# A change to a kernel

A Trainium2 kernel in raw Bass. Each change is traced through the code before it is run; then its result is given, and at the end why.

## The inputs

From the reference program:

~~~python
D_MODEL = 1024
BATCH = 1
SEQ = 256
DEPTH = 2
N_MIXERS = 3
CHUNK = 128
Q_BLOCK = 128
NORM_EPS = 1e-6
MEM_TOKENS = 256
MEM_HEADS = 4
MEM_HEAD_DIM = 128
MEM_WIDTH = MEM_HEADS * MEM_HEAD_DIM
GM_GROUPS = 8
GM_GROUP_DIM = 128
GM_WIDTH = GM_GROUPS * GM_GROUP_DIM
MLA_HEADS = 8
MLA_NOPE = 128
MLA_ROPE = 64
MLA_V = 128
MLA_Q_LORA = 768
MLA_KV_LORA = 256
ROPE_THETA = 10000.0
ML_HEADS = 4
ML_DV = 256
ML_DK = 128
CONV_K = 4
FF_DENSE = 2816
N_EXPERTS = 8
TOP_K = 2
FF_EXPERT = 1792
kernel_name = 'hybrid_gmlp_mla_mlstm_memory_moe_trunk'
~~~

The reference program's inputs, by name, type and shape:

~~~text
x: float32 [1, 256, 1024]
mem: float32 [1, 256, 1024]
positions: int32 [1, 256]
attn_norm: float32 [2, 1024]
mem_norm: float32 [2, 1024]
w_mem_kv: float32 [2, 1024, 1024]
ffn_norm: float32 [2, 1024]
final_norm: float32 [1024]
gm_w_in: float32 [1, 1024, 2560]
gm_v_norm: float32 [1, 1024]
gm_w_s: float32 [1, 8, 128, 128]
gm_b_s: float32 [1, 8, 128]
gm_w_out: float32 [1, 1536, 1024]
mla_w_in: float32 [1, 1024, 1600]
mla_q_norm: float32 [1, 768]
mla_w_uq: float32 [1, 768, 1536]
mla_kv_norm: float32 [1, 256]
mla_w_ukv: float32 [1, 256, 2048]
mla_w_out: float32 [1, 1536, 1024]
ml_w_in: float32 [0, 1024, 3592]
ml_conv_w: float32 [0, 4, 1024]
ml_conv_b: float32 [0, 1024]
ml_gate_b: float32 [0, 8]
ml_h_norm: float32 [0, 1024]
ml_w_out: float32 [0, 1536, 1024]
ff_w_gate: float32 [1, 1024, 2816]
ff_w_up: float32 [1, 1024, 2816]
ff_w_down: float32 [1, 2816, 1024]
moe_w_router: float32 [1, 1024, 8]
moe_b_router: float32 [1, 8]
moe_w_gate: float32 [1, 8, 1024, 1792]
moe_w_up: float32 [1, 8, 1024, 1792]
moe_w_down: float32 [1, 8, 1792, 1024]
~~~

## The kernel

This version passes the check below. Parts that the changes do not touch are left out, as marked.

~~~python
import numpy as np
import concourse.bass as bass
from concourse import mybir
from contextlib import ExitStack
F32 = mybir.dt.float32
F32R = mybir.dt.float32r
I32 = mybir.dt.int32
ALU = mybir.AluOpType
ACT = mybir.ActivationFunctionType
AX = mybir.AxisListType
P = 128
D = 1024
SEQ = 256
NT = SEQ // P
KD = D // P
# ... lines 16 to 27 left out
E = 8
FE = 1792
EB = FE // P
ECH = FE // 2
# ... lines 32 to 38 left out
CAT = KD + MH
BLOCKS = 2 * E + 2
PER_T, PER_S = 6, 2
C_CHUNKS = ((0, 384), (384, 352), (736, 352))
OUT_ROWS = (KD, 0, 4)
# ... lines 44 to 55 left out
def build(nc, x, mem, positions, attn_norm, mem_norm, w_mem_kv, ffn_norm, final_norm,
# ... lines 57 to 68 left out
    def add_kv(layer):
        w = w_mem_kv[layer]
        return [add(w, 0, KD, 0, 256), add(w, 0, KD, 256, 256)], add_wide(w, MEMW)
# ... lines 72 to 74 left out
    U_Q0 = [add(w, 0, KD, 2 * GM + c, 256) for c in (0, 256)]
# ... lines 76 to 81 left out
    for h in range(2):
        gu = [(add(ff_w_gate[0], 0, KD, h * FHALF + c * FCH, FCH),
               add(ff_w_up[0], 0, KD, h * FHALF + c * FCH, FCH)) for c in range(4)]
# ... lines 85 to 88 left out
    U_C = [add(w, 0, KD, c0, n) for c0, n in C_CHUNKS]
    U_Q1 = [add(w, 0, KD, QL + KVL + ROPE + c, 256) for c in (0, 256)]
# ... lines 91 to 102 left out
    def pieces_of(j, i):
        blocks = range(7 * j + (4 if i else 0), 7 * j + (7 if i else 4))
        out = []
        for c in sorted({b // 8 for b in blocks}):
            mine = [b for b in blocks if b // 8 == c]
# ... lines 108 to 129 left out
        before = 2 * u if u < U_FINE else 2 * U_FINE + FINE * (u - U_FINE)
# ... lines 131 to 146 left out
    A_OF = numbered(("q0", 2), ("gv0", 1), ("k0", 2), ("v0", 1), ("gv1", 1), ("gu", 2), ("mix", 2),
# ... lines 148 to 160 left out
    A_RT = A_OF["router"]
    A_MOE = A_OF["experts"]
    T_OF = numbered(("x0", 4), ("mem0", 4), ("ws", 2), ("att0", 8), ("u", 4), ("fn0", 4),
# ... lines 164 to 168 left out
    T_FN = [T_OF["fn0"], T_OF["fn1"]]
# ... lines 170 to 174 left out
    S_GATHER = 14
# ... lines 176 to 179 left out
    N_MEM, N_X, N_FN, N_CQ, N_CKV, N_FINAL = (0, 3), (1, 4), (2, 7), 5, 6, 8
# ... lines 181 to 193 left out
    with ctx:
        def sb(name, shape, dt=F32):
            return ctx.enter_context(nc.sbuf_tensor(name, shape, dt))
        def sem(name):
            return ctx.enter_context(nc.semaphore(name))
# ... lines 199 to 225 left out
        rstd = sb("rstd", [P, 9, 2])
# ... lines 227 to 234 left out
        wr = sb("wr", [P, KD, E])
        br = sb("br", [P, E])
        lane = sb("lane", [P, E])
        gcol = sb("gcol", [P, KD])
# ... lines 239 to 241 left out
        ahead = sb("ahead", [P, NT, E])
        rt = sb("rt", [P, 12, NT, E])
# ... lines 244 to 246 left out
        slot_of = sb("slot_of", [P, NT, E])
        slot_last = sb("slot_last", [P, NT])
        gate_last = sb("gate_last", [P, NT])
        gate_row = sb("gate_row", [P, 2, NT])
# ... lines 251 to 254 left out
        A = [[ctx.enter_context(nc.psum_tensor(f"A{p}{t}", [P, 512], F32)) for t in range(2)]
             for p in range(2)]
        T = [ctx.enter_context(nc.psum_tensor(f"T{b}", [P, 512], F32)) for b in range(2)]
        S = [ctx.enter_context(nc.psum_tensor(f"S{b}", [P, 512], F32)) for b in range(2)]
# ... lines 259 to 266 left out
        mixed_done, route_mm, scat_done = sem("mixed_done"), sem("route_mm"), sem("scat_done")
        a_free = [sem(f"a_free{i}") for i in range(2)]
        t_free = [sem(f"t_free{i}") for i in range(2)]
        s_free = [sem(f"s_free{i}") for i in range(2)]
# ... lines 271 to 279 left out
        xn_done = sem("xn_done")
        vss_done, vrs_done, vn_done = sem("vss_done"), sem("vrs_done"), sem("vn_done")
        max_done = sem("max_done")
        exp_done = sem("exp_done")
        prob_done = sem("prob_done")
        rope_ang, rope_cs, rope_done = sem("rope_ang"), sem("rope_cs"), sem("rope_done")
        kr_copied = sem("kr_copied")
        c_ready = sem("c_ready")
        rt_exp = sem("rt_exp")
        mask_done, route_done = sem("mask_done"), sem("route_done")
        sel_done, sel_turned, selT_set = sem("sel_done"), sem("sel_turned"), sem("selT_set")
        zero_set, zero_in, row_to_set = sem("zero_set"), sem("zero_in"), sem("row_to_set")
        tile_out, half_summed, rstd_0, gcol_in = (sem("tile_out"), sem("half_summed"), sem("rstd_0"),
                                                  sem("gcol_in"))
        router_set, ahead_set = sem("router_set"), sem("ahead_set")
        row_mm = sem("row_mm")
        rows_ready, xg_in, xrow_in = sem("rows_ready"), sem("xg_in"), sem("xrow_in")
# ... lines 297 to 305 stand in the diff
        dve_step = sem("dve_step")
        out_done = sem("out_done")
        block = ctx.enter_context(nc.Block())
        xTv = [a[:, :].rearrange("p (k s) -> p k s", s=SEQ) for a in xT]
        wkv = [a[:, 0:FB * SEQ].rearrange("p (k s) -> p k s", s=SEQ) for a in wk]
        xg = [a[:, 0:KD * P] for a in xT]
        hT = [a[:, KD * P:KD * P + EB * P] for a in xT]
        xs = [a[:, 0:NT * D].rearrange("p (t d) -> p t d", t=NT) for a in wk]
        ys = [a[:, NT * D:NT * D + D] for a in wk]
        xrow, yrow = R1[:, 0:D], R1[:, D:2 * D]
        xn = R1[:, :].rearrange("p (t d) -> p t d", t=NT)
        gu = xn
        lat = xn
        memt = R2[:, :].rearrange("p (t d) -> p t d", t=NT)
        gv = memt
        qn = R2[:, :].rearrange("p (h s) -> p h s", h=HEADS)
        xnT = R2[:, :].rearrange("p (k s) -> p k s", k=KD)
# ... lines 323 to 334 left out
        PPT = R1[:, 1024:2048].rearrange("p (a b) -> p a b", a=2)
        iota = R3[:, 3072:3072 + P]
        xfirst = R3[:, 2 * ECH:2 * ECH + D]
        sel_end = kr[:, 0].rearrange("p t s -> p (t s)")
        rows_n = R2[:, :].rearrange("p (t d) -> p t d", t=NT)
        y_from = [[R2[:, 0:D], R2[:, D:2 * D]], [R3[:, 2 * ECH:2 * ECH + D], GB1[:, :]]]
        qr = GB1[:, :].rearrange("p (t h r) -> p t h r", t=NT, h=HEADS)
        qrT = GB2[:, :].rearrange("p (i s) -> p i s", i=4)
        tmp = R3[:, 3072:4096].rearrange("p (i t h r) -> p i t h r", i=4, t=NT, h=4)
        gained, out_last = R2[:, 0:512], R2[:, 512:D]
        junk, junk_v, junk_end = R3[:, 3072:4096], R3[:, 2048:3072], R1[:, D:2 * D]
        mem_heads = [Heads(MEM_GROUPS, S_MEM[i], T_OF[f"att{i}"], last, KD, mv)
                     for i, last in enumerate((T_OF["att0"] + 7, T_OF["att1 last"]))]
        lat_heads = Heads(LAT_GROUPS, S_LAT, T_OF["lat"], T_OF["lat"] + 11, 0, lv)
        def piece(ring, slots, u, i):
            at = (u % slots) * UNIT
            return ring[:, at + bounds(u)[i]:at + bounds(u)[i + 1]]
# ... lines 352 to 357 stand in the diff
        @block.sync
        def _(sp):
            def load(u, src):
                k, n = shape_of(u)
                at = (u % RAW) * UNIT
                if u >= RAW:
                    sp.wait_ge(lo_done, n_pieces(u - RAW + 1))
                dst = raw[:, at:at + k * n]
                if u in (U_QR, *U_UQ):
                    dst = dst.rearrange("p (k h c) -> p k h c", k=k, h=src.shape[2])
                    for kk in range(k):
                        done = raw_full if kk == k - 1 else blocks_in
                        sp.dma_start(dst[:, kk], src[:, kk]).then_inc(done[u % RAW], 16)
                else:
                    sp.dma_start(dst.rearrange("p (k n) -> p k n", n=n), src
                                 ).then_inc(raw_full[u % RAW], 16)
            sp.dma_start(GB2[0:1, :], attn_norm[0:1, :]).then_inc(gb2_first, 16)
# ... lines 375 to 395 left out
            def expert_loads(e, ve):
                for j in range(MU):
# ... lines 398 to 413 left out
                    if j == 5:
                        for b in range(2):
                            sp.wait_ge(s_free[b], ve + S_MOE // 2 + 1)
# ... lines 417 to 423 left out
            with sp.Fori(0, E) as e:
                expert_loads(e, e)
            sp.wait_ge(route_done, 1)
            rounds = sp.value_load(nround[0:1, 0:1], min_val=E, max_val=2 * E)
            with sp.If(rounds > E):
                with sp.Fori(0, E) as e:
                    expert_loads(e, e + E)
# ... lines 431 to 440 left out
        def _(pe):
            def a_job(j):
                if j >= 2:
                    pe.wait_ge(a_free[j % 2], 2 * (j // 2))
                return A[j % 2]
# ... lines 446 to 449 left out
            def s_job(j):
                if j >= 2:
                    pe.wait_ge(s_free[j % 2], j // 2)
                return S[j % 2]
# ... lines 454 to 487 left out
            def heads_T(u, j, acts, late=(), between=None):
                bank = a_job(j)[0]
# ... lines 490 to 495 left out
            def transposes(j, blocks):
                bank = t_job(j)
                for i, b in enumerate(blocks):
                    last = nc.tensor.transpose(bank[:, i * P:(i + 1) * P], b, ident[:, :])
                last.then_inc(t_done, 1)
            def transposed(*jobs):
                for j in jobs:
                    pe.wait_ge(t_free[j % 2], 2 * (j // 2 + 1))
# ... lines 504 to 541 left out
            def out_projection(layer, stages, inside, count=6):
                pair = [None, None]
                for i in range(count):
                    r, c = i // 2, i % 2
                    stages[i]()
                    if r == 0:
                        pair[c] = a_job(A_OUT[layer] + c)
# ... lines 549 to 554 left out
            for half in range(2):
                nc.tensor.matmul(A[1][half][:, :], ones[0:1, :], GB2[0:1, half * 512:(half + 1) * 512],
# ... lines 557 to 566 left out
            pair = a_job(A_Q[0])
            for kk in range(KD):
# ... lines 569 to 573 left out
                for i in range(2):
                    last = three(pair[i][:, 0:SEQ], (part(hi, 0, kk, i * P, P), part(lo, 0, kk, i * P, P)),
                                 [a[:, kk, :] for a in xTv], kk == 0, kk == KD - 1)
            last.then_inc(used, 1)
            heads_T(U_Q0[1], A_Q[0] + 1, xTv)
            pair = a_job(A_GV[0])
# ... lines 580 to 590 left out
            pair = a_job(A_V[0])
# ... lines 592 to 597 left out
            pair = a_job(A_GV[1])
# ... lines 599 to 603 left out
            pair = a_job(A_GU)
# ... lines 605 to 608 left out
            def mix(j):
                pair = a_job(A_MIX + j)
# ... lines 611 to 615 left out
            pair = a_job(A_GU + 1)
# ... lines 617 to 626 left out
            out_projection(0, (lambda: transposed(att.t_out(2), att.t_out(3)), lambda: gated_T(1),
                               lambda: transposed(T_U, T_U + 1), nothing,
                               lambda: transposed(T_U + 2, T_U + 3), nothing),
                           {0: {2: lambda: mix(1)}, 5: {2: lambda: half_T(xn, "fn0", T_FN[0], 0)}})
            def turn_fn(t):
                pe.wait_ge(xn_done, XN_OF["fn0"] + 2 + t + 1)
                transposes(T_FN[0] + 2 + t, [xn[:, t, (4 + i) * P:(5 + i) * P] for i in range(4)])
            def first_gate(u, pair):
                beside = {(0, 0, 0): lambda: transposed(T_FN[0]),
                          (0, 1, 0): lambda: transposed(T_FN[0] + 1),
                          (0, 1, 2): lambda: turn_fn(0),
                          (1, 0, 4): lambda: (turn_fn(1), transposed(T_FN[0] + 2)),
                          (1, 1, 4): lambda: transposed(T_FN[0] + 3)}
                for half in range(2):
                    for t in range(NT):
                        for kk in range(4 * half, 4 * half + 4):
# ... lines 643 to 646 left out
                            last = three(pair[t][:, 0:FCH], [a[:, kk, t * P:(t + 1) * P] for a in xTv],
                                         (part(hi, u, kk, 0, FCH), part(lo, u, kk, 0, FCH)),
                                         kk == 0, kk == KD - 1)
                last.then_inc(used, 1)
            for hf in range(2):
# ... lines 652 to 659 left out
                for c in range(4):
                    if hf == 0 and c == 0:
                        first_gate(gu_units[c][0], a_job(j0))
                    else:
                        project(gu_units[c][0], a_job(j0 + 2 * c), xTv)
# ... lines 665 to 668 left out
                    project(gu_units[c][1], a_job(j0 + 2 * c + 1), xTv)
                transposed(tj, tj + 1, tj + 2, tj + 3)
                pairs = []
                for i in range(4):
                    second, c = divmod(i, 2)
                    if not second:
                        pairs.append(a_job(j0 + 8 + c))
# ... lines 676 to 688 left out
            pair = a_job(A_V[1])
# ... lines 690 to 694 left out
            for i in range(3):
                project(U_C[i], a_job(A_C + i), wkv,
# ... lines 697 to 707 left out
            project(U_QR, a_job(A_UQ), xTv, before={4: lambda: transposed(T_C + 2, T_C + 3)})
# ... lines 709 to 711 left out
            for i in range(2):
                u, pair = U_UQ[i], a_job(A_UQ + 1 + i)
# ... lines 714 to 720 left out
            kvT = [a[:, QL // P:KD, :] for a in xTv]
            def keys_values(i):
                u, pair = U_UKV[i], a_job(A_UKV + 2 * i)
                for hh in range(4):
                    project_T(u, pair[hh // 2][:, (hh % 2) * SEQ:(hh % 2 + 1) * SEQ], kvT, hh * 256, hh == 0)
                pair = a_job(A_UKV + 2 * i + 1)
# ... lines 727 to 750 left out
            def rows_8():
                attend(att, 0, lat_scores)
                transposed(mem_heads[1].t_out(2), mem_heads[1].t_out(3))
            def rows_0():
                attend(att, 3, lat_scores)
                transposed(att.t_out(0), att.t_out(1))
            def rows_4():
                attend(att, 6, lat_scores)
                transposed(att.t_out(3))
            out_projection(1, (rows_8, nothing, rows_0, nothing),
                           {0: {3: lambda: attend(att, 1, lat_scores)}, 1: {2: stage_2},
                            2: {2: lambda: transposed(att.t_out(2)),
                                3: lambda: attend(att, 4, lat_scores)},
                            3: {2: lambda: attend(att, 5, lat_scores)}}, 4)
            def turn_h(t, half):
                j = A_OUT[1] + half
# ... lines 767 to 781 stand in the diff
                    nc.tensor.matmul(bank[:, :], rows[:, 0:P], rows[:, 0:512], start=True, stop=True)
            rows_4()
# ... lines 784 to 791 stand in the diff
                    for kk in range(4):
                        if (t, c, kk) in beside:
                            beside[t, c, kk]()
                        if t == 0:
                            split_ready(u, kk)
# ... lines 797 to 807 stand in the diff
            nc.tensor.matmul(pair[0][:, 0:E], tris[:, :], mask[:, 0, :], start=True, stop=True)
            nc.tensor.matmul(pair[1][:, 0:E], ones[:, :], mask[:, 0, :], start=True, stop=False)
            spin(5, S[1])
            pe.wait_ge(mask_done, 2)
            nc.tensor.matmul(pair[1][:, 0:E], tris[:, :], mask[:, 1, :], start=False, stop=True
                             ).then_inc(route_mm, 1)
            for t in range(NT):
                last = nc.tensor.matmul(total, ones[:, :], mask[:, t, :], start=t == 0, stop=t == NT - 1)
            last.then_inc(route_mm, 1)
            spin(3, S[1])
            for b in range(2):
                bank, cols = s_job(S_GATHER + b), slice(b * 512, (b + 1) * 512)
                for n, (src, t) in enumerate(((xs[0], 0), (xs[0], 1), (xs[1], 0), (xs[1], 1))):
                    if b == 0 and n < 2:
                        pe.wait_ge(xs_hi, t + 1)
                        pe.wait_ge(sel_done, t + 1)
                    if n == 2 and b == 0:
# ... lines 825 to 831 left out
            rounds = pe.value_load(nround[0:1, 0:1], min_val=E, max_val=2 * E)
            for b in range(2):
                pe.wait_ge(s_free[(S_GATHER + b) % 2], S_GATHER // 2 + 1)
                transposes(T_MOE + b, [xfirst[:, (4 * b + i) * P:(4 * b + i + 1) * P] for i in range(4)])
            spin(2, A[A_RT % 2][1], wk[0])
# ... lines 837 to 845 left out
            def scatter(c):
                pe.wait_ge(y_hi, c + 1)
                pe.wait_ge(y_lo, c + 1)
                for t in range(NT):
                    for n in range(2):
                        last = nc.tensor.matmul(A[c][t][:, :], selT[:, t * P:(t + 1) * P],
# ... lines 852 to 854 left out
            def hidden_expert(ve, c, before=None):
                p, n = ((0, 0), (0, 0), (1, 0), (1, 0), (0, 1), (0, 2), (1, 1))[c]
                pe.wait_ge(a_free[p], emptied_by(p, ve, n))
                for kk in range(KD):
                    if before and kk in before:
                        before[kk]()
                    j, i = divmod(KD * c + kk, 7)
                    u = U_MOE + j
                    split_ready(u, i, ve)
                    last = three(banks[c][:, :], [a[:, kk * P:(kk + 1) * P] for a in xg],
                                 (part(hi, u, i, 0, 512), part(lo, u, i, 0, 512)), kk == 0, kk == KD - 1)
                    if i == 6:
                        last.then_inc(used, 1)
                    elif kk == KD - 1:
# ... lines 869 to 881 left out
            def down(ve, i):
                u, c, second = U_MOE + 8 + i, i // 2, i % 2
                if i == 0:
                    for s in (S_MOE + 2, S_MOE + 3):
                        pe.wait_ge(s_free[s % 2], ve * (PER_S // 2) + s // 2)
# ... lines 887 to 891 left out
                for k, n in products:
# ... lines 893 to 896 left out
                    last = three(S[(S_MOE + n) % 2][:, :], [a[:, kk * P:(kk + 1) * P] for a in hT],
# ... lines 898 to 934 left out
        def _(act):
            def act_copy(out, in_):
                return nc.scalar.activation(out, in_, ACT.Copy)
# ... lines 938 to 966 left out
            def two_heads(u, j, out):
                act.wait_ge(used, u + 1)
                act_copy(out, A[j % 2][0][:, :].rearrange("p (h s) -> p h s", h=2)
                         ).then_inc(a_free[j % 2], 2)
            def attend(a, g, scale_of):
                if g + 1 < a.n:
# ... lines 973 to 977 left out
                    for i in range(len(hs)):
                        last = nc.scalar.activation(PP[:, (g + 1) % 2, i * n:(i + 1) * n],
                                                    S[gg % 2][:, i * n:(i + 1) * n], ACT.Exp,
                                                    bias=nb[:, gg, i:i + 1], scale=scale_of(t),
                                                    accum_out=den[:, gg, i:i + 1])
                    last.then_inc(s_free[gg % 2], 1)
# ... lines 984 to 997 left out
            def scaled(n, t):
                return rstd[:, n, t:t + 1]
# ... lines 1000 to 1009 left out
            for i in range(2):
                act_copy(mq[:, i, :], A[A_Q[0] % 2][i][:, 0:SEQ]).then_inc(a_free[A_Q[0] % 2], 1)
# ... lines 1012 to 1019 left out
            def gelu(u, j, dst, i):
                act.wait_ge(used, u + 1)
                for t in range(NT):
                    nc.scalar.activation(dst[:, t, i * 512:(i + 1) * 512], A[j % 2][t][:, :], ACT.Gelu,
                                         scale=scaled(N_X[0], t)).then_inc(a_free[j % 2], 1)
# ... lines 1025 to 1038 left out
            act_copy(mv[:, 0, :], A[j % 2][0][:, :]).then_inc(a_free[j % 2], 1)
# ... lines 1040 to 1066 left out
            half_hi(T_FN[0], xTv, 0)
            split(c1 + 2, 0, (0,))
            def turned_hi(t):
                t_hi(T_FN[0] + 2 + t, xTv[0][:, 4:8, t * P:(t + 1) * P])
            def row_squares(t):
                n = N_FN[0]
# ... lines 1073 to 1082 left out
            act.wait_ge(rstd_done, N_FN[0] + 1)
            for hf in range(2):
# ... lines 1085 to 1089 left out
                for c in range(4):
# ... lines 1091 to 1096 left out
                    for t in range(NT):
                        nc.scalar.activation(fsilu[:, t, :], A[j % 2][t][:, 0:FCH], ACT.Silu,
                                             scale=scaled(N_FN[0], t)).then_inc(a_free[j % 2], 1)
# ... lines 1100 to 1125 left out
            act_copy(mv[:, 0, :], A[j % 2][0][:, :]).then_inc(a_free[j % 2], 1)
# ... lines 1127 to 1129 left out
            for i, (c0, n) in enumerate(C_CHUNKS):
                j = A_C + i
                act.wait_ge(used, U_C[i] + 1)
                if c0 + n > D:
                    nc.scalar.activation(kraw[:, 0, :], A[j % 2][0][:, D - c0:n], ACT.Copy,
                                         scale=scaled(N_X[1], 0))
                    n = D - c0
                nc.scalar.activation(lat[:, 0, c0:c0 + n], A[j % 2][0][:, 0:n], ACT.Copy,
                                     scale=scaled(N_X[1], 0)).then_inc(a_free[j % 2], 1)
# ... lines 1139 to 1151 left out
            act_copy(qr[:, 0, :, :], A[A_UQ % 2][0][:, :].rearrange("p (h r) -> p h r", h=HEADS)
# ... lines 1153 to 1155 left out
            for i in range(2):
# ... lines 1157 to 1159 left out
                act_copy(qn[:, 4 * i:4 * i + 2, :], A[j % 2][0][:, :].rearrange("p (h s) -> p h s", h=2)
# ... lines 1161 to 1163 left out
            def keys_values(i):
                u, j = U_UKV[i], A_UKV + 2 * i
                act.wait_ge(used, u + 1)
                act_copy(kn[:, 4 * i:4 * i + 2, :], A[j % 2][0][:, :].rearrange("p (h s) -> p h s", h=2)
                         ).then_inc(a_free[j % 2], 1)
                j += 1
                act_copy(lv[:, 0, i * 512:(i + 1) * 512], A[j % 2][0][:, :]).then_inc(a_free[j % 2], 1)
# ... lines 1171 to 1190 left out
            def router_in(t, half):
                j = T_FN[1] + 2 * t + half
                act_copy(xnT[:, 4 * half:4 * half + 4, t * P:(t + 1) * P], t_bank(j)
                         ).then_inc(t_free[j % 2], 2)
            def half_square(t, half):
                j, n = A_OUT[1] + half, N_FN[1]
# ... lines 1197 to 1202 left out
                nc.scalar.activation(junk[:, half * 512:(half + 1) * 512], h[:, t, half * 512:(half + 1) * 512],
                                     ACT.Square, scale=D ** -0.5, accum_out=half_sum[:, t, half:half + 1]
                                     ).then_inc(done, 1)
            def rows_hi(t):
                act.wait_ge(xn_done, XN_OF["fn1"] + 2 * t + 2)
                if t:
                    act.wait_ge(rstd_done, N_FN[1] + 1)
                else:
                    act.wait_ge(rstd_0, 1)
                nc.scalar.activation(xs[0][:, t, :], xn[:, t, :], ACT.Copy, scale=scaled(N_FN[1], t)
# ... lines 1213 to 1227 left out
            for t in range(NT):
                nc.scalar.activation(rows_n[:, t, :], xn[:, t, :], ACT.Copy, scale=scaled(N_FN[1], t)
                                     ).then_inc(rows_ready, 1)
            def first_rows():
                act.wait_ge(row_mm, 1)
                act_copy(xfirst[:, 0:512], S[S_GATHER % 2][:, :]).then_inc(s_free[S_GATHER % 2], 1)
# ... lines 1234 to 1238 left out
            def output_rows(c, ve):
# ... lines 1240 to 1242 left out
                act_copy(yrow[:, c * 512:(c + 1) * 512], S[(S_MOE + c) % 2][:, :]
                         ).then_inc(s_free[(S_MOE + c) % 2], 1)
            def output_hi(c):
# ... lines 1246 to 1249 left out
                act_copy(ys[0][:, c * 512:(c + 1) * 512], S[(S_MOE + c) % 2][:, :]).then_inc(y_hi, 1)
# ... lines 1251 to 1259 left out
            def hidden_hi(c, tj, ve):
                for n, blocks in enumerate((4, 3)):
                    j, at = tj + n, (7 * c + 4 * n) * P
                    act.wait_ge(t_done, ve * PER_T + j + 1)
                    act_copy(hT[0][:, at:at + blocks * P], T[j % 2][:, 0:blocks * P]
# ... lines 1265 to 1272 left out
            rounds = act.value_load(nround[0:1, 0:1], min_val=E, max_val=2 * E)
            U, t1 = U_MOE, T_MOE + 2
            with act.Fori(0, rounds) as ve:
                output_rows(0, ve)
                output_rows(1, ve)
                split(U + 2, ve)
                silu(0, ve)
                split(U + 3, ve)
                split(U + 4, ve)
                silu(1, ve)
                split(U + 5, ve)
                split(U + 6, ve)
                silu(2, ve)
                hidden_hi(0, t1, ve)
                split(U + 7, ve)
                split(U + 8, ve)
                silu(3, ve)
                split(U + 9, ve)
                hidden_hi(1, t1 + 2, ve)
                split(U + 10, ve)
                split(U + 11, ve)
                with act.If(ve < rounds - 1):
# ... lines 1295 to 1311 stand in the diff
                    act.wait_ge(tile_summed, n)
                nc.scalar.activation(junk_end[:, cols], h[:, t, cols], ACT.Square, scale=D ** -0.5,
                                     accum_out=half_sum[:, t, c:c + 1]).then_inc(tile_summed, 1)
            act.wait_ge(last_gained, 1)
            act.wait_ge(rstd_done, N_FINAL + NT)
            nc.scalar.activation(out_last, gained, ACT.Copy, scale=scaled(N_FINAL, 1)).then_inc(last_out, 1)
        @block.vector
        def _(dve):
            steps = [0]
            def step(ins):
                steps[0] += 1
                ins.then_inc(dve_step, 1)
                dve.wait_ge(dve_step, steps[0])
            def split(u, it=0, ids=None):
                for i in range(len(bounds(u)) - 1) if ids is None else ids:
                    dve.wait_ge(hi_done, n_pieces(u, it) + i + 1)
# ... lines 1328 to 1330 left out
            def normalise(n, src, dst, gain):
                dve.wait_ge(rstd_done, n + 1)
                for t in range(NT):
                    nc.vector.scalar_tensor_tensor(dst[:, t, :], src[:, t, :], rstd[:, n, t:t + 1],
# ... lines 1335 to 1343 left out
            def memory_scale(layer):
                dve.wait_ge(rstd_done, N_X[layer] + 1)
                step(nc.vector.tensor_scalar(qscale[:, layer, :], rstd[:, N_X[layer], :], MEM_SCALE, None,
# ... lines 1347 to 1355 left out
            def maxima(a, g, scale_of, causal):
                if g + 1 < a.n:
                    t, hs, n = a.groups[g + 1]
                    gg = a.s0 + g + 1
                    bank = S[gg % 2][:, :].rearrange("p (h s) -> p h s", h=len(hs))
# ... lines 1361 to 1368 left out
                if g >= 1:
                    t, hs, _ = a.groups[g - 1]
                    blocks = slice(a.cat0 + hs[0], a.cat0 + hs[0] + len(hs))
                    t_lo(a.t_out(g - 1), xTv[1][:, blocks, t * P:(t + 1) * P],
                         xTv[0][:, blocks, t * P:(t + 1) * P], len(hs))
            def probabilities(a, g):
                if g + 1 < a.n:
                    t, hs, n = a.groups[g + 1]
                    gg = a.s0 + g + 1
                    dve.wait_ge(s_free[gg % 2], gg // 2 + 1)
# ... lines 1379 to 1390 left out
            def memory_values(layer, us):
                j = A_V[layer]
                dve.wait_ge(used, us[1] + 1)
                nc.vector.tensor_copy(mv[:, 1, :], A[j % 2][1][:, :]).then_inc(a_free[j % 2], 1)
            def add_residual(j, c0, n, u):
                dve.wait_ge(used, u + 1)
                for t in range(NT):
                    nc.vector.tensor_tensor(h[:, t, c0:c0 + n], A[j % 2][t][:, 0:n], h[:, t, c0:c0 + n],
# ... lines 1399 to 1401 left out
            def times_gain0(half, t):
# ... lines 1403 to 1405 left out
                nc.vector.tensor_tensor(xn[:, t, cols], h[:, t, cols], A[1][half][:, :], ALU.mult
# ... lines 1407 to 1472 left out
            def gate(jj):
# ... lines 1474 to 1476 left out
                for i in range(4):
                    g = 4 * jj + i
                    u_g = gu[:, :, g * P:(g + 1) * P]
                    mixed = A[j % 2][i // 2][:, (i % 2) * SEQ:(i % 2 + 1) * SEQ]
# ... lines 1481 to 1502 left out
            half_lo(T_FN[0], xTv, 0)
# ... lines 1504 to 1506 left out
            for t in range(NT):
                nc.vector.tensor_tensor(h[:, t, 512:D], A[j % 2][t][:, :], h[:, t, 512:D], ALU.add
# ... lines 1509 to 1512 left out
            half_lo(T_FN[0], xTv, 1)
            split(c1 + 2)
            dve.wait_ge(rstd_done, N_FN[0] + 1)
# ... lines 1516 to 1538 left out
            for hf in range(2):
# ... lines 1540 to 1545 left out
                for c in range(4):
# ... lines 1547 to 1553 left out
                    for t in range(NT):
                        nc.vector.scalar_tensor_tensor(fhid[:, t, c * FCH:(c + 1) * FCH],
                                                       A[ju % 2][t][:, 0:FCH], rstd[:, N_FN[0], t:t + 1],
# ... lines 1557 to 1587 left out
            for i, (c0, n) in enumerate(C_CHUNKS):
                j = A_C + i
                dve.wait_ge(used, U_C[i] + 1)
                if c0 + n > D:
                    nc.vector.tensor_scalar(kraw[:, 1, :], A[j % 2][1][:, D - c0:n], rstd[:, N_X[1], 1:2],
                                            None, ALU.mult)
                    n = D - c0
                nc.vector.tensor_scalar(lat[:, 1, c0:c0 + n], A[j % 2][1][:, 0:n], rstd[:, N_X[1], 1:2], None,
# ... lines 1596 to 1599 left out
            for t in range(NT):
                for n, c0, c1 in ((N_CQ, 0, QL), (N_CKV, QL, D)):
                    last = nc.vector.scalar_tensor_tensor(lat[:, t, c0:c1], lat[:, t, c0:c1],
                                                          rstd[:, n, t:t + 1], GB1[:, c0:c1],
# ... lines 1604 to 1629 left out
            nc.vector.tensor_copy(qr[:, 1, :, :], A[A_UQ % 2][1][:, :].rearrange("p (h r) -> p h r", h=HEADS)
# ... lines 1631 to 1634 left out
            for i in range(2):
# ... lines 1636 to 1642 left out
                nc.vector.tensor_copy(qn[:, 4 * i + 2:4 * i + 4, :],
                                      A[j % 2][1][:, :].rearrange("p (h s) -> p h s", h=2)
# ... lines 1645 to 1647 left out
            def keys_values(i):
                u, j = U_UKV[i], A_UKV + 2 * i
                dve.wait_ge(used, u + 1)
                nc.vector.tensor_copy(kn[:, 4 * i + 2:4 * i + 4, :],
                                      A[j % 2][1][:, :].rearrange("p (h s) -> p h s", h=2)
                                      ).then_inc(a_free[j % 2], 1)
                j += 1
                nc.vector.tensor_copy(lv[:, 1, i * 512:(i + 1) * 512], A[j % 2][1][:, :]
# ... lines 1656 to 1669 left out
            def add_tile(t, c):
# ... lines 1671 to 1676 left out
                nc.vector.tensor_tensor(h[:, t, cols], A[j % 2][t][:, :], h[:, t, cols], ALU.add
                                        ).then_inc(a_free[j % 2], 1)
            def gain_tile(t, c):
                j = A_OUT[1] + c
                dve.wait_ge(a_free[j % 2], 2 * (j // 2) + t + 1)
                cols = slice(c * 512, (c + 1) * 512)
                nc.vector.tensor_tensor(xn[:, t, cols], h[:, t, cols], GB1[:, cols], ALU.mult).then_inc(xn_done, 1)
            def rows_lo(t, c0, n):
                dve.wait_ge(xs_hi, t + 1)
                nc.vector.scalar_tensor_tensor(xs[1][:, t, c0:c0 + n], xn[:, t, c0:c0 + n], rstd[:, N_FN[1], t:t + 1],
                                               xs[0][:, t, c0:c0 + n].bitcast(F32), ALU.mult, ALU.subtract
                                               ).then_inc(xs_done, 1)
            mask, lg, oh1, oh2 = (rt[:, i] for i in (0, 1, 3, 4))
            def choose(t):
                j = A_RT
                if t:
                    dve.wait_ge(rstd_done, N_FN[1] + 1)
# ... lines 1694 to 1700 stand in the diff
                step(nc.vector.max_index(which[:, t, :], top[:, t, :], lg[:, t, :]))
                step(nc.vector.tensor_tensor(rt[:, 3:5, t, :], lane[:, :].unsqueeze(1).to_broadcast([P, 2, E]),
                                             which[:, t, 0:2].unsqueeze(2).to_broadcast([P, 2, E]), ALU.is_equal))
                nc.vector.tensor_tensor(mask[:, t, :], oh1[:, t, :], oh2[:, t, :], ALU.add).then_inc(mask_done, 1)
            add_tile(0, 0)
            add_tile(0, 1)
            dve.wait_ge(gb1_in, 80)
            gain_tile(0, 0)
            gain_tile(0, 1)
            add_tile(1, 0)
            gain_tile(1, 0)
            split(U_MOE, 0, (0,))
            rows_lo(0, 0, D)
            dve.wait_ge(rout_in, 32)
            choose(0)
            add_tile(1, 1)
            gain_tile(1, 1)
# ... lines 1718 to 1722 left out
            j = A_RT + 1
            dve.wait_ge(route_mm, NT + 1)
            for t in range(NT):
                nc.vector.tensor_scalar(sel[:, t * P:(t + 1) * P], iota, A[j % 2][t][:, 0:1],
# ... lines 1727 to 1729 left out
            step(nc.vector.tensor_reduce(r1[:, 7, 0:1], A[A_RT % 2][0][:, E:2 * E], AX.X, ALU.max))
            step(nc.vector.tensor_scalar(r1[:, 7, 1:2], r1[:, 7, 0:1], P + 0.5, float(E), ALU.is_gt, ALU.mult))
            nc.vector.tensor_scalar(nround[:, :], r1[:, 7, 1:2], float(E), None, ALU.add).then_inc(route_done, 1)
            for t in range(NT):
                nc.vector.tensor_copy(ahead[:, t, :], A[j % 2][t][:, 0:E]).then_inc(a_free[j % 2], 1)
            dve.wait_ge(a_free[j % 2], 2 * (j // 2 + 1))
            nc.vector.tensor_tensor(r1[:, 2, :], top[:, :, 1], top[:, :, 0], ALU.subtract).then_inc(ahead_set, 1)
            dve.wait_ge(row_mm, 2)
            nc.vector.tensor_copy(xfirst[:, 512:D], S[(S_GATHER + 1) % 2][:, :]
                                  ).then_inc(s_free[(S_GATHER + 1) % 2], 1)
            def gathered_lo(tj, it, banks=(0, 1)):
                for b in banks:
                    j, cols = tj + b, slice(b * 512, (b + 1) * 512)
                    dve.wait_ge(t_free[j % 2], it * PER_T + 2 * (j // 2) + 1)
                    nc.vector.tensor_tensor(xg[1][:, cols], T[j % 2][:, :], xg[0][:, cols].bitcast(F32),
                                            ALU.subtract).then_inc(t_free[j % 2], 1)
            def output_lo(c):
                dve.wait_ge(y_hi, c + 1)
                cols = slice(c * 512, (c + 1) * 512)
                nc.vector.tensor_tensor(ys[1][:, cols], S[(S_MOE + c) % 2][:, :], ys[0][:, cols].bitcast(F32),
                                        ALU.subtract).then_inc(y_lo, 1)
            def add_rows(k, t):
                step(nc.vector.scalar_tensor_tensor(h[:, t, :], y_from[k][t], gate_row[:, k, t:t + 1],
# ... lines 1753 to 1760 stand in the diff
            def multiply(i, ve):
                if i < 3:
                    dve.wait_ge(chunk_done, ve * 6 + 2 * i + 2)
                else:
                    dve.wait_ge(used, ve * MU + U_MOE + GU_UNITS)
                p, n = ((0, 1), (1, 1), (0, 3), (1, 3))[i]
                dve.wait_ge(a_free[p], emptied_by(p, ve, n))
                dve.wait_ge(t_done, ve * PER_T + T_MOE + 2)
                up, n = (banks[2 * i + 1][:, :], 512) if i < 3 else (banks[6][:, 256:512], 256)
                nc.vector.tensor_tensor(ehid[:, 512 * i:512 * i + n], up, esilu[:, 0:n], ALU.mult
                                        ).then_inc(a_free[p], 1)
            def hidden_lo(c, tj, ve):
                for n, blocks in enumerate((4, 3)):
                    j, at = tj + n, (7 * c + 4 * n) * P
                    dve.wait_ge(t_free[j % 2], ve * PER_T + 2 * (j // 2) + 1)
                    nc.vector.tensor_tensor(hT[1][:, at:at + blocks * P], T[j % 2][:, 0:blocks * P],
                                            hT[0][:, at:at + blocks * P].bitcast(F32), ALU.subtract
# ... lines 1778 to 1787 left out
            step(nc.vector.tensor_tensor(r1[:, 0, :], oh1[:, :, E - 1], r1[:, 5, :], ALU.mult))
            step(nc.vector.tensor_tensor(r1[:, 1, :], oh2[:, :, E - 1], r1[:, 6, :], ALU.mult))
            nc.vector.tensor_tensor(gate_last[:, :], r1[:, 0, :], r1[:, 1, :], ALU.add).then_inc(gate_set, 1)
            dve.wait_ge(gate_set, 1)
            dve.wait_ge(route_done, 1)
            rounds = dve.value_load(nround[0:1, 0:1], min_val=E, max_val=2 * E)
# ... lines 1794 to 1801 left out
                split(U + 6, ve)
                split(U + 7, ve)
                hidden_lo(0, t1, ve)
                multiply(2, ve)
                split(U + 8, ve)
                multiply(3, ve)
                split(U + 9, ve)
                hidden_lo(1, t1 + 2, ve)
                split(U + 10, ve)
                split(U + 11, ve)
                with dve.If(ve < rounds - 1):
                    gathered_lo(t1 + 4, ve)
                    split(U, ve + 1)
                    split(U + 1, ve + 1)
            dve.wait_ge(gates_set, 1)
            dve.wait_ge(y_back, 16 * 2 * NT)
# ... lines 1818 to 1827 stand in the diff
            nc.vector.tensor_tensor(gained, h[:, 1, 512:D], GB2[:, 512:D], ALU.mult).then_inc(last_gained, 1)
            dve.wait_ge(xrow_in, rounds * 16)
            for t in range(NT):
                dve.wait_ge(rstd_done, N_FINAL + t + 1)
                for c in range(2 - t):
                    cols = slice(c * 512, (c + 1) * 512)
                    nc.vector.scalar_tensor_tensor(xn[:, t, cols], h[:, t, cols], rstd[:, N_FINAL, t:t + 1],
                                                   GB2[:, cols], ALU.mult, ALU.mult).then_inc(xn_done, 1)
        @block.gpsimd
        def _(pool):
            steps = [0]
            def step(ins):
                steps[0] += 1
                ins.then_inc(pool_step, 1)
                pool.wait_ge(pool_step, steps[0])
            def gain(dst, vector, done, n=D):
# ... lines 1844 to 1847 left out
            def norm(n, n_values=D):
                pool.wait_ge(ssum_done, 2 * n + 2)
                inverse_rms(rstd[:, n, :], ssum[:, n, :], n_values, rstd_done, NT)
# ... lines 1851 to 1862 left out
            nc.gpsimd.iota(lane[:, :], pattern=[[1, E]], base=0, channel_multiplier=0,
# ... lines 1864 to 1874 left out
            pool.dma_start(wr[:, :, :], moe_w_router[0].rearrange("(k p) e -> p k e", p=P)).then_inc(rout_in, 16)
# ... lines 1876 to 1885 left out
            norm(N_FN[0])
# ... lines 1887 to 1902 left out
            nc.gpsimd.tensor_tensor(wr[:, :, :], wr[:, :, :], gcol[:, :].unsqueeze(2).to_broadcast([P, KD, E]),
                                    ALU.mult).then_inc(router_set, 1)
            pool.wait_ge(t_done, T_FN[1])
            gain(GB2[:, :], final_norm, gb2_in)
            n = N_FN[1]
            for t in range(NT):
                pool.wait_ge(half_summed, t + 1)
                pool.wait_ge(ssum_done, 2 * n + t + 1)
                step(nc.gpsimd.tensor_scalar(rstd[:, n, t:t + 1], half_sum[:, t, 0:1], half_sum[:, t, 1:2], EPS,
                                             ALU.add, ALU.add))
                nc.gpsimd.tensor_tensor(rstd[:, n, t:t + 1], rstd[:, n, t:t + 1], mhalf[:, 0:1], ALU.pow
# ... lines 1914 to 1922 left out
            step(nc.gpsimd.tensor_scalar(r1[:, 8, 0:1], r1[:, 7, 1:2], -float(P) / E, None, ALU.mult))
            step(nc.gpsimd.tensor_scalar(slot_last[:, :], slot_of[:, :, E - 1], r1[:, 8, 0:1], None, ALU.add))
# ... lines 1925 to 1930 left out
            step(nc.gpsimd.tensor_scalar(rowv, slot_of[:, :, :], P - 0.5, float(P * (E - 1)), ALU.is_gt, ALU.mult))
            step(nc.gpsimd.tensor_tensor(rowv, rowv, slot_of[:, :, :], ALU.add))
            step(nc.gpsimd.tensor_scalar(rt[:, 5, 0, :], lane[:, :], float(P), None, ALU.mult))
            step(nc.gpsimd.tensor_tensor(rowv, rowv, rt[:, 5, 0, :].unsqueeze(1).to_broadcast([P, NT, E]), ALU.add))
            step(nc.gpsimd.tensor_tensor(rowk, oh, rowv.unsqueeze(1).to_broadcast([P, 2, NT, E]), ALU.mult))
# ... lines 1936 to 1939 left out
            step(nc.gpsimd.tensor_scalar(r1[:, 8, 1:2], r1[:, 7, 1:2], float(P), float(P * (E - 1)), ALU.mult, ALU.add))
            step(nc.gpsimd.tensor_scalar(row_kept[:, :, :], rowf[:, 0], r1[:, 8, 1:2], None, ALU.is_lt))
            nc.gpsimd.tensor_scalar(rowf[:, 1], rowf[:, 0], r1[:, 8, 1:2], None, ALU.is_lt).then_inc(row_to_set, 1)
            pool.wait_ge(zero_in, 16 * (BLOCKS - 1))
            pool.wait_ge(y_stored, 16)
            pool.wait_ge(rows_ready, NT)
            pool.wait_ge(row_to_set, 1)
            for k in range(2):
                for t in range(NT):
                    pool.indirect_dma_start(slot_rows, bass.IndirectOffsetOnAxis(row_to[:, k, t:t + 1], 0),
                                            rows_n[:, t, :], None).then_inc(xg_in, 16)
            pool.wait_ge(gate_set, 1)
            nc.gpsimd.tensor_tensor(gate_row[:, :, :], rowf[:, 1], r1[:, 5:7, :], ALU.mult).then_inc(gates_set, 1)
            pool.wait_ge(route_done, 1)
            rounds = pool.value_load(nround[0:1, 0:1], min_val=E, max_val=2 * E)
            pool.wait_ge(xg_in, 16 * 2 * NT)
            pool.wait_ge(y_stored, rounds * 16 + 16)
            step(nc.gpsimd.tensor_tensor(row_from[:, :, :], row_to[:, :, :], row_kept[:, :, :], ALU.mult))
            for k in range(2):
                for t in range(NT):
# ... lines 1960 to 1973 stand in the diff
                                        ).then_inc(rstd_done, 1)
INPUTS = ["x", "mem", "positions", "attn_norm", "mem_norm", "w_mem_kv", "ffn_norm", "final_norm",
          "gm_w_in", "gm_v_norm", "gm_w_s", "gm_b_s", "gm_w_out",
          "mla_w_in", "mla_q_norm", "mla_w_uq", "mla_kv_norm", "mla_w_ukv", "mla_w_out",
          "ff_w_gate", "ff_w_up", "ff_w_down",
          "moe_w_router", "moe_b_router", "moe_w_gate", "moe_w_up", "moe_w_down"]
def kernel(**inputs):
    import concourse.bacc as bacc
    from concourse.bass_utils import run_bass_kernel_spmd
    nc = bacc.Bacc("TRN2", target_bir_lowering=False, num_devices=1)
    arrays = {f"in_{name}": np.ascontiguousarray(inputs[name]) for name in INPUTS}
    steps = np.arange(0, ROPE, 2, dtype=np.float32) / np.float32(ROPE)
    arrays["in_rope_freq"] = (1.0 / np.float32(10000.0) ** steps).astype(np.float32)
    args = [nc.dram_tensor(name, a.shape, mybir.dt.from_np(a.dtype), kind="ExternalInput").ap()
            for name, a in arrays.items()]
    out = nc.dram_tensor("out_0", (1, SEQ, D), F32, kind="ExternalOutput").ap()
# ... lines 1990 to 1992 left out
~~~

## The check

Each version is built for the chip and then run in the instruction-level simulator with its race detector on. The run must end, and the outputs must be finite and agree with the reference within bounds. A version can fail by a data race, a semaphore race, a deadlock, NaN or inf, wrong values, a read of memory that it has not written, or a refusal by the build. The simulator fills memory that was never written with NaN and refuses most reads of bytes that still belong to an earlier tile.

## Change 1, to the kernel above

~~~diff
--- before.py
+++ after.py
@@ -297,9 +297,8 @@
         chunk_done = sem("chunk_done")
         y_stored, y_back = sem("y_stored"), sem("y_back")
         y_hi, y_lo, y0_done = sem("y_hi"), sem("y_lo"), sem("y0_done")
-        gate_set, rows_added, tile_summed, tile1_rows = (sem("gate_set"), sem("rows_added"),
-                                                         sem("tile_summed"), sem("tile1_rows"))
-        row_scaled, gates_set = sem("row_scaled"), sem("gates_set")
+        gate_set, rows_added, tile_summed = sem("gate_set"), sem("rows_added"), sem("tile_summed")
+        gates_set = sem("gates_set")
         last_gained, last_out = sem("last_gained"), sem("last_out")
         xs_hi, xs_done = sem("xs_hi"), sem("xs_done")
         act_step = sem("act_step")
@@ -352,6 +351,7 @@
         def part(ring, u, kk, c0, n):
             at = (u % SPLIT) * UNIT + kk * shape_of(u)[1] + c0
             return ring[:, at:at + n]
+        logit_bank = (S[0], A[A_RT % 2][1])
         banks = [A[0][0], A[0][1], A[1][0], A[1][1], A[0][0], A[0][1], A[1][0]]
         def emptied_by(p, ve, n):
             return ve * 4 + 2 * ((A_MOE + 1 - p) // 2) + n
@@ -767,15 +767,18 @@
                 pe.wait_ge(a_free[j % 2], 2 * (j // 2) + t + 1)
                 transposes(T_FN[1] + 2 * t + half,
                            [h[:, t, (4 * half + i) * P:(4 * half + i + 1) * P] for i in range(4)])
-            def logits(t, half):
-                transposed(T_FN[1] + 2 * t + half)
-                if t == 0 and half == 0:
-                    a_job(A_RT)
-                    pe.wait_ge(router_set, 1)
-                for kk in range(4 * half, 4 * half + 4):
-                    last = nc.tensor.matmul(A[A_RT % 2][t][:, 0:E], xnT[:, kk, t * P:(t + 1) * P], wr[:, kk, :],
+            def logits(t, *blocks):
+                for kk in blocks:
+                    if kk in (0, 4):
+                        transposed(T_FN[1] + 2 * t + kk // 4)
+                    if t == 0 and kk == 0:
+                        pe.wait_ge(s_free[0], S_GATHER // 2)
+                        pe.wait_ge(router_set, 1)
+                    if t == 1 and kk == 0:
+                        a_job(A_RT)
+                    last = nc.tensor.matmul(logit_bank[t][:, 0:E], xnT[:, kk, t * P:(t + 1) * P], wr[:, kk, :],
                                             start=kk == 0, stop=kk == KD - 1)
-                if half:
+                if kk == KD - 1:
                     last.then_inc(route_mm, 1)
             def spin(n, bank, rows=xT[0]):
                 for _ in range(n):
@@ -784,8 +787,11 @@
             pair = [A[(A_OUT[1] + c) % 2] for c in range(2)]
             beside = {(1, 0, 0): lambda: (transposed(att.t_out(4)), turn_h(0, 0)),
                       (1, 0, 2): lambda: (transposed(att.t_out(5)), turn_h(0, 1)),
-                      (1, 1, 2): lambda: turn_h(1, 0),
-                      (1, 1, 3): lambda: (logits(0, 0), logits(0, 1))}
+                      (1, 0, 3): lambda: logits(0, 0),
+                      (1, 1, 0): lambda: logits(0, 1, 2),
+                      (1, 1, 1): lambda: logits(0, 3, 4),
+                      (1, 1, 2): lambda: (logits(0, 5), turn_h(1, 0)),
+                      (1, 1, 3): lambda: logits(0, 6, 7)}
             for t in range(NT):
                 for c in range(2):
                     u = U_OUT[1][2][c]
@@ -797,11 +803,15 @@
                         last = three(pair[c][t][:, :], [a[:, 4 + kk, t * P:(t + 1) * P] for a in xTv],
                                      (part(hi, u, kk, 0, 512), part(lo, u, kk, 0, 512)), False, kk == 3)
                     last.then_inc(used if t else tile_out, 1)
-            logits(1, 0)
+            logits(1, 0, 1)
+            spin(1, S[1])
+            logits(1, 2, 3)
             spin(1, S[1])
             turn_h(1, 1)
             spin(3, S[1])
-            logits(1, 1)
+            logits(1, 4, 5)
+            spin(1, S[1])
+            logits(1, 6, 7)
             pair, total = a_job(A_RT + 1), A[A_RT % 2][0][:, E:2 * E]
             mask = rt[:, 0]
             pe.wait_ge(mask_done, 1)
@@ -1295,17 +1305,12 @@
                     gathered_hi(t1 + 4, ve)
                     split(U, ve + 1)
                     split(U + 1, ve + 1)
-            act.wait_ge(gates_set, 1)
-            act.wait_ge(y_back, 16 * 2 * NT)
-            for k in range(2):
-                nc.scalar.activation(y_from[k][1], y_from[k][1], ACT.Copy, scale=gate_row[:, k, 1:2]
-                                     ).then_inc(row_scaled, 1)
             act.wait_ge(sel_turned, 1)
             act_copy(selT[:, :], T[0][:, 0:NT * P]).then_inc(selT_set, 1)
             output_hi(0)
             output_hi(1)
             for n in range(4):
-                c, t = divmod(n, 2)
+                t, c = divmod(n, 2)
                 cols = slice(c * 512, (c + 1) * 512)
                 act.wait_ge(rows_added, n + 1)
                 if n:
@@ -1694,7 +1699,7 @@
                 else:
                     dve.wait_ge(rstd_0, 1)
                 dve.wait_ge(route_mm, t + 1)
-                nc.vector.scalar_tensor_tensor(lg[:, t, :], A[j % 2][t][:, 0:E], rstd[:, N_FN[1], t:t + 1],
+                nc.vector.scalar_tensor_tensor(lg[:, t, :], logit_bank[t][:, 0:E], rstd[:, N_FN[1], t:t + 1],
                                                br[:, :], ALU.mult, ALU.add).then_inc(a_free[j % 2], 1)
                 dve.wait_ge(a_free[j % 2], 2 * (j // 2) + t + 1)
                 step(nc.vector.max(top[:, t, :], lg[:, t, :]))
@@ -1753,8 +1758,6 @@
                                                     h[:, t, :], ALU.mult, ALU.add))
             def add_output(t, c):
                 dve.wait_ge(scat_done, 2 * c + t + 1)
-                if t:
-                    dve.wait_ge(tile1_rows, 32)
                 cols = slice(c * 512, (c + 1) * 512)
                 nc.vector.scalar_tensor_tensor(h[:, t, cols], A[c][t][:, :], gate_last[:, t:t + 1],
                                                h[:, t, cols], ALU.mult, ALU.add).then_inc(rows_added, 1)
@@ -1818,10 +1821,12 @@
             for k in range(2):
                 add_rows(k, 0)
             output_lo(0)
+            add_rows(0, 1)
+            output_lo(1)
             add_output(0, 0)
-            output_lo(1)
+            add_output(0, 1)
+            add_rows(1, 1)
             add_output(1, 0)
-            add_output(0, 1)
             add_output(1, 1)
             dve.wait_ge(gb2_in, 48)
             dve.wait_ge(rows_added, 4)
@@ -1960,14 +1965,9 @@
                     pool.indirect_dma_start(y_from[k][t], None, slot_rows,
                                             bass.IndirectOffsetOnAxis(row_from[:, k, t:t + 1], 0)
                                             ).then_inc(y_back, 16)
-            for k in range(2):
-                pool.wait_ge(row_scaled, k + 1)
-                if k:
-                    pool.wait_ge(tile1_rows, 16)
-                pool.dma_start(h[:, 1, :], y_from[k][1], accum_op=ALU.add).then_inc(tile1_rows, 16)
             n = N_FINAL
             for t in range(NT):
-                pool.wait_ge(tile_summed, t + 3)
+                pool.wait_ge(tile_summed, 2 * t + 2)
                 step(nc.gpsimd.tensor_scalar(rstd[:, n, t:t + 1], half_sum[:, t, 0:1], half_sum[:, t, 1:2], EPS,
                                              ALU.add, ALU.add))
                 nc.gpsimd.tensor_tensor(rstd[:, n, t:t + 1], rstd[:, n, t:t + 1], mhalf[:, 0:1], ALU.pow
~~~

### Trace

1. Hunks in order.
 - Semaphores `tile1_rows` and `row_scaled` are removed; `gates_set` stays.
 - `logit_bank = (S[0], A[A_RT % 2][1])` is new.
 - `logits` takes block lists, puts tile 0 in S[0], waits on `s_free[0]`, and moves `a_job(A_RT)` to tile 1.
 - `beside` spreads the tile 0 logits over (1,0,3) to (1,1,3).
 - The tile 1 logits are cut into pairs with extra `spin(1, S[1])`.
 - ACT loses the scaling of `y_from[k][1]` with its `gates_set` and `y_back` waits; the final squares run tile-major.
 - `choose` reads `logit_bank[t]`.
 - `add_output` loses the `tile1_rows` wait.
 - The DVE tail gains `add_rows(0, 1)` and `add_rows(1, 1)`, and the outputs are reordered.
 - Pool loses the accumulating DMAs and waits `tile_summed` at `2 * t + 2`.

2. S[0] before the first logit. Could attention still be reading it? `s_job(j)` waits `s_free[j % 2] >= j // 2`; for job 14 that is `s_free[0] >= 7`, the releases of jobs 0, 2, ..., 12. The new line `pe.wait_ge(s_free[0], S_GATHER // 2)` asks for the same 7. The visible release in `attend` sits on the last Exp, which needs the maxima, so DVE's reads are earlier too.

3. S[0] after the logits. Job 14 waits for 7 again, which is already true, so that wait does not protect choose(0)'s read. The read increments `a_free`, DVE waits for that, then steps to `mask_done`. PE has `pe.wait_ge(mask_done, 1)` and then 2 before the gathers. The read is ordered before the overwrite.

4. The accumulation group in S[0]: `start=kk == 0`, then kk 1 to 7. Between them PE writes the A pair, T banks (`turn_h(1, 0)`) and nothing visible in S[0]; tile 1's spins go to S[1]. The Trainium skill's PSUM page says a first matmul clears the written bits of its own bank and the quadrants it writes, so S[0]'s sums survive.

5. `a_free` accounting. What is the parity of A_RT? The old code called `a_job(A_RT)` at (1,1,3), before the c=1 bank of tile 1 was finished. It could only succeed if A_RT shares parity with A_OUT[1], whose c=0 job is released by `add_tile(0,0)` and `add_tile(1,0)`. Those give `2*(A_RT//2)`. choose(0) now adds one, possibly before PE reaches its moved wait. Can this increment stand in for a missing release? DVE runs `add_tile(1, 0)`, then `gain_tile(1, 0)`, which waits for that release, and only later `choose(0)`. The threshold is already reached by then, so no false pass exists. choose waits `2*(j//2)+t+1`, giving +1 and +2 as before.

6. Tile 1 logits go to A[A_RT%2][1]. `logits(1, 0, 1)` calls `a_job(A_RT)` at kk 0, after add_tile(1,0)'s read. `total` in A[A_RT%2][0] comes later on PE, so the same wait covers it. DVE's choose(1) reads bank 1, and `total` waits for `mask_done` 2.

7. Block coverage. Tile 0: (0), (1,2), (3,4), (5), (6,7). Tile 1: (0,1), (2,3), (4,5), (6,7). Each gives 0 to 7 once. `if kk == KD - 1` fires once per tile, so `route_mm` reaches 1 and 2, then 3 and 4 as before.

8. Transposed inputs and deadlock. kk 0 of tile 0 at (1,0,3) waits for router_in(0,0), whose `turn_h(0, 0)` ran at (1,0,0). kk 4 at (1,1,1) waits for router_in(0,1), turned at (1,0,2). Could ACT need a later PE event first? Tile 0's half squares need only tile 0's adds. If half_square(1,0) stood before router_in(0,1), it would need the end of (1,0), still earlier than (1,1,1). ACT's order in 1213 to 1227 is left out; if something waiting on the end of (1,0) stood before router_in(0,0), PE would stop. Nothing printed shows that. `router_set` comes from Pool before its `t_done >= T_FN[1]` wait, so it does not need this stage.

9. DVE in the same stretch: choose(0) precedes `add_tile(1, 1)`. It needs `route_mm` 1, issued at (1,1,3) before the unit ends, and no tile 0 logit needs add_tile(1,1). `turn_h(1, 0)` needs only add_tile(1,0). No cycle appears. Tile 1's kk 4 comes after `turn_h(1, 1)`.

10. `spin(1, S[1])` additions: the existing spin stood after the first half of logits(1) with no wait of its own. The new first one comes two blocks into that half, after `transposed(att.t_out(5))` at (1,0,2). Those attention outputs follow the Exp reads of the last score groups. Closed so far as printed; the exact group count is left out.

11. Removed ACT waits. ACT later writes `selT`, `ys[0]`, `junk_end` and `out_last`. `junk_end` is R1[:, D:2D], which is `yrow`, read by stores. Is a store possibly in flight? The square waits `rows_added >= n+1`; DVE got there after `y_back >= 64`; Pool issued those gathers after `y_stored >= rounds*16+16`. The chain still covers it. `selT` follows `sel_turned`, a PE event; its address is left out. ys[0] lies at wk columns 2048 to 3071, outside xs and outside the first 512 columns used by spin.

12. Tile 1 arithmetic. Formerly ACT scaled the rows and Pool accumulated them. Now `add_rows(k, 1)` computes `y_from[k][1]*gate_row[:, k, 1:2] + h[:, 1, :]`. The operands are R2[:, D:2D] and GB1, fp32 in SBUF, complete after `y_back` 64 and `gates_set`, both waited on just above. Each add goes through `step`, so the read-after-write on h is awaited; the skill's VectorE page says the DRAIN alone would not make that safe. Both k terms appear once per tile.

13. Order of outputs: (0,0), (0,1), rows(1,1), (1,0), (1,1). `scat_done` thresholds are 1, 3, 2, 4. Scatter 1 needs `y_lo` 2, and `output_lo(1)` precedes every add_output, so DVE does not wait on itself. output_lo(1) needs only ACT's output_hi(1). ACT's `t, c = divmod(n, 2)` yields the same four pairs in the same order, so `rows_added` n+1 names the right half.

14. Pool: `tile_summed` 2 means both halves of tile 0; 4 means both of tile 1. ACT's self-wait orders the increments. DVE's `xn[:, 1, 0:512]` overlaps `junk_end`, but it waits for `rstd_done` N_FINAL+2, behind all four squares. `gained` overwrites R2[:, 0:512], last read by add_rows(0,0), which was stepped. `out_last` follows `last_gained`.

15. Weighing: the riskiest new access is tile 0's logits in S[0]; `pe.wait_ge(s_free[0], 7)` closes it in front and `mask_done` behind. The main open item is ACT's hidden order around router_in(0,0). The forecast is a pass.

Verdict before the run: it passes the check (chance of passing: 88 in 100).

### Result

The version passed the check. It also gave the right result on a Trainium2 chip.

## Why change 1 passed

A near version failed with a data race:

~~~text
PsumBankConflict: PSUM bank conflict (core 0): DVE READ(S0) and the earlier PE WRITE(S0) both use PSUM bank 6, partitions 0-31, and nothing orders them: the earlier instruction is PE instruction #2759 and engine DVE is only synchronized with PE instructions through #2751.
Prior Instruction I-3880 :  PE Matmult out=[dt.float32@S0_set+8:[[512, 128], [1, 8]]] in=[dt.float32@wr_set+24:[[64, 128], [1, 8]], dt.float32@R2_set+896:[[2048, 128], [1, 128]]] start_tensor_calc=False stop_tensor_calc=False tile_size=(128, 128) tile_position=(0, 0) 
[cut]
~~~

From that version to this one:

~~~diff
--- before.py
+++ after.py
@@ -352,4 +352,5 @@
             at = (u % SPLIT) * UNIT + kk * shape_of(u)[1] + c0
             return ring[:, at:at + n]
+        logit_bank = (S[0], A[A_RT % 2][1])
         banks = [A[0][0], A[0][1], A[1][0], A[1][1], A[0][0], A[0][1], A[1][0]]
         def emptied_by(p, ve, n):
@@ -774,5 +775,7 @@
                         pe.wait_ge(s_free[0], S_GATHER // 2)
                         pe.wait_ge(router_set, 1)
-                    last = nc.tensor.matmul(S[0][:, t * E:(t + 1) * E], xnT[:, kk, t * P:(t + 1) * P], wr[:, kk, :],
+                    if t == 1 and kk == 0:
+                        a_job(A_RT)
+                    last = nc.tensor.matmul(logit_bank[t][:, 0:E], xnT[:, kk, t * P:(t + 1) * P], wr[:, kk, :],
                                             start=kk == 0, stop=kk == KD - 1)
                 if kk == KD - 1:
@@ -810,5 +813,4 @@
             spin(1, S[1])
             logits(1, 6, 7)
-            a_job(A_RT)
             pair, total = a_job(A_RT + 1), A[A_RT % 2][0][:, E:2 * E]
             mask = rt[:, 0]
@@ -1698,5 +1700,5 @@
                     dve.wait_ge(rstd_0, 1)
                 dve.wait_ge(route_mm, t + 1)
-                nc.vector.scalar_tensor_tensor(lg[:, t, :], S[0][:, t * E:(t + 1) * E], rstd[:, N_FN[1], t:t + 1],
+                nc.vector.scalar_tensor_tensor(lg[:, t, :], logit_bank[t][:, 0:E], rstd[:, N_FN[1], t:t + 1],
                                                br[:, :], ALU.mult, ALU.add).then_inc(a_free[j % 2], 1)
                 dve.wait_ge(a_free[j % 2], 2 * (j // 2) + t + 1)
~~~

The riskiest place is DVE's read of tile 0's logits while PE already forms tile 1's. In `choose(0)`, `dve.wait_ge(route_mm, t + 1)` waits only for tile 0's kk 7. PE then issues `logits(1, 0, 1)` without waiting for that read.

The near version put both tiles in S[0], at `t * E`. Its message names a PE write at `S0_set+8`, with `wr_set+24` and `R2_set+896`. These are tile 1's columns and kk 3, since 3*8 = 24 and 3*256+128 = 896. DVE was ordered only through #2751, likely tile 0's kk 7, and the write is #2759. The columns are disjoint, but the bank is the same.

The rule comes from the message and the Trainium skill's PSUM page: two engines must be ordered per bank and quadrant, not per address. The page says that two engines accessing one bank and quadrant at the same time raise `PSUM_COLLISION` on the chip, disjoint columns included. The near version on a chip: not run.

`logit_bank = (S[0], A[A_RT % 2][1])` gives tile 1 another bank. `a_job(A_RT)` at t 1, kk 0 orders its first write after `add_tile(1, 0)`. PE's next visible writes to S[0] are the gathers, behind `pe.wait_ge(mask_done, 1)`, which DVE raises after its read. The kernel before the change was protected likewise by `A[A_RT % 2][t]`, one bank per tile.

The trace in hindsight. The forecast was right. Steps 3 and 6 decided it: S[0] is rewritten only after `mask_done`, and tile 1's logits go to A[A_RT%2][1] behind `a_job(A_RT)`. Step 4 adds that tile 1's spins use S[1]. The trace did not spell out that one shared bank would collide at disjoint columns, though its steps cover the case.

Step 8 left ACT's hidden order around `router_in` open, and the run settles that no deadlock lies there. Step 10 left the last score groups before the new spins uncounted, and step 11 left the address of `selT` open. The simulator pass reports no race at either, and the chip gave the right result.

To carry over. When a PSUM result moves to a new bank, or its matmuls are issued earlier, check for every bank whether PE writes any column of it between the increment that releases a reader and that reader's completion. Disjoint columns do not help.
